# A change to a kernel

A Trainium2 kernel in raw Bass. Each change is traced through the code before it is run; then its result is given, and at the end why.

## The inputs

From the reference program:

~~~python
D_MODEL = 1024
BATCH = 1
SEQ = 1024
DEPTH = 1
ATT_HEADS = 8
HEAD_DIM = 64
D_ATT = ATT_HEADS * HEAD_DIM
Q_BLOCK = 128
ATT_SCALE = HEAD_DIM ** -0.5
FORGET_BIAS_MEAN = 2.0
D_CONV = 256
CONV_WIDTH = 31
POOL_WINDOWS = (2, 4, 8, 16)
N_POOL = len(POOL_WINDOWS)
POOL_GROUP = 64
D_POOL = N_POOL * POOL_GROUP
D_MIX = D_ATT + D_CONV + D_POOL
D_IN = 3 * D_ATT + ATT_HEADS + 2 * D_CONV + D_POOL
D_FF = 2816
FFN_CONV_WIDTH = 3
EPS = 1e-6
NEG = -1e30
DA_HEADS = 4
DA_QK = DA_HEADS * 2 * HEAD_DIM
DA_V = DA_HEADS * 2 * HEAD_DIM
NA_HEADS = 8
NA_W = NA_HEADS * HEAD_DIM
GRID_W = 64
NA_ROWS = 8
NA_COLS = 16
D_FF_2 = int(math.ceil(8 * D_MODEL / 3 / 256) * 256)
IN_COLS = 2 * DA_QK + DA_V + 3 * NA_W + 2 * D_MODEL
NEG_2 = -1e30
_drawn_inputs = setup_inputs
def setup_inputs(seed=0):
    out = dict(first_inputs(seed))
    for name, value in second_inputs(seed + 1).items():
        if name != "x":
            out[name + "_2"] = value
    return out
def setup_inputs(seed=0):
    import zlib
    import numpy as np
    out = dict(_drawn_inputs(seed))
    spreads = {}
    factors = {'norm1_g': 2.802,
     'q_norm_g': 8.0,
     'k_norm_g': 8.0,
     'conv_ln_g': 12.213,
     'conv_ln_b': 11.513,
     'norm2_g': 3.092,
     'lambda_q1_2': 8.0,
     'subln_w_2': 23.155,
     'rpb_2': 25.915,
     'post_mix_w_2': 19.899,
     'pre_ffn_w_2': 13.922,
     'post_ffn_w_2': 27.422,
     'conv_dw_b': 4.28}
    for name, (base, spread) in spreads.items():
        noise = np.random.default_rng([zlib.crc32(name.encode()), seed]).standard_normal(out[name].shape)
        drawn = base * np.exp(spread * noise) if base else spread * noise
        out[name] = __import__('jax').numpy.asarray(drawn.astype(out[name].dtype))
    for name, factor in factors.items():
        out[name] = (out[name] * factor).astype(out[name].dtype)
    return out
~~~

## The kernel

This version passes the check below. Parts that the changes do not touch are left out, as marked.

~~~python
from collections import namedtuple
from contextlib import ExitStack
import numpy as np
import concourse.bass as bass
from concourse import mybir
F32 = mybir.dt.float32
F32R = mybir.dt.float32r
ALU = mybir.AluOpType
ACT = mybir.ActivationFunctionType
P = 128
NTOK = 1024
NT = 8
EPS = 1e-6
NEG = -1e30
NFF = 22
# ... lines 16 to 27 left out
C_ID, C_MASK, C_ONE, C_BLK, C_INV, C_EPS, C_IW, C_SEL = 0, 128, 256, 384, 386, 418, 419, 424
NCST = 432
HALF = [slice(0, 512), slice(512, 1024)]
# ... lines 31 to 44 left out
def weight_tiles():
# ... lines 46 to 60 left out
    t += [("wa", n, 512) for n in range(NT)]
    t += [("wb", n, 512) for n in range(NT)]
# ... lines 63 to 70 left out
TILE = {(name, key): s for s, (name, key, _) in enumerate(TILES)}
# ... lines 72 to 76 left out
    for s, (name, key, _) in enumerate(TILES):
# ... lines 78 to 88 left out
EVENTS = gemm_events()
GEM = {ev: n + 1 for n, ev in enumerate(EVENTS)}
GEM_END = [max(n for (s, _), n in GEM.items() if s == t) for t in range(len(TILES))]
LOW = {}
def low_engines():
    count = {"d": 0, "p": 0}
    g0, wb0 = TILE["w2in", ("g", 0)], TILE["wb", 0]
# ... lines 96 to 98 left out
        LOW[s] = (on, count[on])
low_engines()
SEMAPHORES = """
    aev apo bev bh bl bqs brc brn brv brw bsph bspl bsq bst bvt cc cuc cum dcst dcum dev dg0 dg1 dinv dld0 dld1
    dld2 dld3 dnck0 dnck1 dpl0 dpl1 dqs0 dqs1 dsp0 dsp1 dsp2 dsp3 dstk0 dstk1 dstk2 dsum dtab0 dtab1 dum dx2
# ... lines 104 to 111 stand in the diff
    def __init__(self, queue, ins):
        self.queue, self.ins = queue, ins
    def then_inc(self, sem, n=1):
        self.ins.then_inc(sem, n)
        self.queue.counted(sem, n)
class Queue:
    def __init__(self, e):
        self.e, self.met, self.count, self.own = e, {}, {}, None
    def wait_ge(self, sem, n):
        if n > 0 and self.met.get(id(sem), 0) < n:
            self.met[id(sem)] = n
            self.e.wait_ge(sem, n)
# ... lines 124 to 129 left out
    def act(self, out, in_, func, **kw):
        return Issued(self, self.e.activation(out, in_, func, **kw))
    def tt(self, out, a, b, op):
        return Issued(self, self.e.tensor_tensor(out, a, b, op))
    def stt(self, out, a, s, b, op0, op1):
        return Issued(self, self.e.scalar_tensor_tensor(out=out, in0=a, scalar=s, in1=b, op0=op0, op1=op1))
    def ts(self, out, a, s1, s2, op0, op1=None):
        if s2 is None:
            return Issued(self, self.e.tensor_scalar(out, a, s1, None, op0))
        return Issued(self, self.e.tensor_scalar(out, a, s1, s2, op0, op1))
    def negmax(self, out, a, b, low, scale=1.0):
        return Issued(self, self.e.tensor_tensor_reduce(out=out, in0=a, in1=b, scale=-scale, scalar=3.0e38, op0=ALU.add,
                                                        op1=ALU.min, accum_out=low))
    def dot(self, out, a, b, total):
        return Issued(self, self.e.tensor_tensor_reduce(out=out, in0=a, in1=b, scale=1.0, scalar=0.0, op0=ALU.mult,
# ... lines 145 to 157 left out
    def dma(self, out, in_):
        out, in_ = [x.bitcast(F32) if x.dtype == F32R else x for x in (out, in_)]
        return Issued(self, self.e.dma_start(out, in_))
class Area:
    def __init__(self, nc, lo, hi):
        self.nc, self.lo, self.at, self.hi = nc, lo, lo, hi
    def get(self, name, shape, dt=F32):
        size = int(np.prod(shape[1:])) * 4
        Area.made += 1
        t = self.nc.alloc_sbuf_tensor_at(f"{name}_{Area.made}", list(shape), dt, offset=self.at)
# ... lines 168 to 171 left out
class Program:
    def __init__(self, nc, io, ctx):
        self.nc, self.io, self.S = nc, io, Sems(*[ctx.enter_context(nc.semaphore("s_" + n)) for n in SEMAPHORES])
        full = Area(nc, BASE, TOP)
        self.vec = full.get("vec", [P, NVEC])
        self.cst = full.get("cst", [P, NCST])
# ... lines 178 to 183 left out
        self.wh = full.get("wh", [P, 2, 1024], F32R)
# ... lines 185 to 189 left out
        self.ident = self.cst[:, C_ID:C_ID + 128]
        self.ones = self.cst[:, C_ONE:C_ONE + 128]
        self.epsc = self.cst[:, C_EPS:C_EPS + 1]
        self.blk = self.cst[:, C_BLK:C_BLK + 2]
# ... lines 194 to 206 left out
        self.scolN = small[:, 16:32]
# ... lines 208 to 228 left out
        w.at = mark
# ... lines 230 to 234 left out
        w.at = nacc_end + 7 * 4096
# ... lines 236 to 238 left out
        w.at = mark
# ... lines 240 to 258 left out
        w.at = mark
        self.cv1 = [w.get("cv", [P, NTOK]) for _ in range(2)]
        w.at = fmark
# ... lines 262 to 269 left out
        w.at = gap_lo + 26 * 1024
# ... lines 271 to 278 left out
        self.gt = [gap.get("gt", [P, NTOK]) for _ in range(2)]
        last = Area(nc, tab_lo, TOP)
        mid = Area(nc, va_lo, pt_hi)
        self.tabS = [last.get("tabS", [P, 1664]), mid.get("tabS", [P, 1664])]
        self.mcN = last.get("mc", [P, 128], F32R)
# ... lines 284 to 289 stand in the diff
        self.XT = [mid.get("XT", [P, 512]) for _ in range(4)]
        self.sqh = mid.get("sqh", [P, 512])
        self.YSN = [mid.get("YS", [P, NTOK]) for _ in range(2)]
        self.RBN = mid.get("RBc", [P, NTOK])
        a, b, c = self.stk2
        self.qk3 = [(c[0], c[1]), (a[1], a[2]), (b[0], b[1])]
        self.km3 = [(c[2], a[0]), (b[2], qm1)]
# ... lines 297 to 300 left out
        w.at = lo + 76 * 1024
        self.ga = [w.get("ga", [P, NTOK]) for _ in range(8)]
        w.at = mark
# ... lines 304 to 307 left out
        self.sqT = [self.sq3[0][:, c] for c in HALF]
        late = [Area(nc, at, at + 4096).get("wt", [P, 1024], F32R) for at in (w.at - 12288, w.at - 4096)]
        w.at = lo + 4096
# ... lines 311 to 314 left out
        places = [(late[0][:, :], late[1][:, :])] + [(self.UH2[:, i, :], self.UL2[:, i, :]) for i in (4, 5)]
        places.append((self.wh[:, LAST8 % 2, :], self.wl[:, LAST8 % 2, :]))
        self.wlast = [(h[:, c], l[:, c]) for h, l in places for c in HALF]
# ... lines 318 to 323 left out
    def w_load(self, q, s):
        name, key, w = TILES[s]
        if s >= 2:
            q.wait_ge(self.S.wlP if LOW[s - 2][0] == "p" else self.S.wlD, LOW[s - 2][1])
# ... lines 328 to 333 left out
    def w_halves(self, s):
        if s >= LAST8:
            return self.wlast[s - LAST8]
        return self.wh[:, s % 2, 0:TILES[s][2]], self.wl[:, s % 2, 0:TILES[s][2]]
    def w_freed(self, q, s):
        if s >= LAST8:
            q.wait_ge(self.S.gem, GEM_END[TILE["down2", (3, 7)] if s < LAST8 + 6 else LAST8 - 2])
        elif s >= 2:
            q.wait_ge(self.S.gem, GEM_END[s - 2])
    def w_high(self, q, s):
        w = TILES[s][2]
        q.wait_ge(self.S.raw0 if s % 2 == 0 else self.S.raw1, 16 * (s // 2 + 1))
        self.w_freed(q, s)
        q.act(self.w_halves(s)[0], self.raw[:, s % 2, 0:w], ACT.Copy).then_inc(self.S.wh)
    def w_low(self, q, s):
        w = TILES[s][2]
        h, l = self.w_halves(s)
        q.wait_ge(self.S.wh, s + 1)
        q.tt(l, self.raw[:, s % 2, 0:w], f32(h), ALU.subtract).then_inc(self.S.wlP if LOW[s][0] == "p" else self.S.wlD)
    def w_ready(self, q, s):
        q.wait_ge(self.S.wlP if LOW[s][0] == "p" else self.S.wlD, LOW[s][1])
        return self.w_halves(s)
    def half_product(self, q, s, hi, lo, nk, half, b, m=P, ready=None, ks=None, first=True, last=True, aside=None):
        h, l = self.w_ready(q, s)
        out, c = self.bank(b)[0:m, :], HALF[half]
        ks = list(range(nk)) if ks is None else ks
# ... lines 360 to 368 left out
        if last:
            t.then_inc(self.S.gem)
            assert q.count[id(self.S.gem)] == GEM[s, half if (s, half) in GEM else 0]
    def product(self, q, s, hi, lo, nk, pr, m=P, ready=None, ks=None, aside=None):
        for half in range(2):
            self.half_product(q, s, hi, lo, nk, half, 2 * pr + half, m, ready, ks, True, True, aside)
# ... lines 375 to 378 left out
    def norm_sqrt(self, q, n, w):
        q.wait_ge(self.S.nst, n)
        q.wait_ge(self.S.nrc, n - 1)
        q.act(self.scol[:, 0:w], self.bank(7)[:, 0:w], ACT.Sqrt, bias=self.epsc, scale=1.0 / 1024).then_inc(self.S.nsq)
# ... lines 383 to 385 left out
    def norm_rows(self, q, n, col, t0, t1):
        q.wait_ge(self.S.nrc, n)
        for t in range(t0, t1):
            i = q.mm(self.pair(2)[:, t * 128:t * 128 + 128], col[:, t - t0:t - t0 + 1].to_broadcast([P, P]), self.ident,
# ... lines 390 to 418 left out
    def turned(self, b, w):
# ... lines 420 to 423 left out
    def turned_copy(self, q, pt, n, c, w, q0, tail):
        q.wait_ge(self.S.tr, n + 1)
        q.wait_ge(self.S.pv, tail)
        out = pt[:, c:c + w, q0:q0 + 128]
        if n % 2 == 0:
            q.act(out, self.turned(4, w), ACT.Copy).then_inc(self.S.pta)
        else:
            q.copy(out, self.turned(5, w)).then_inc(self.S.ptd)
    def value_part(self, q, sweep, kc, acts, b0, free, s, between=None):
        h, l = self.w_ready(q, s)
        for t in range(4):
# ... lines 435 to 448 left out
            if kc == 3 or t == 3:
                i.then_inc(self.S.gem)
# ... lines 451 to 467 left out
    def a_done(self, q, name):
        q.wait_ge(self.S.gem, GEM[self.a_tile(name), 1])
    def pe_a(self, q):
        S = self.S
        q.wait_ge(S.dcst, 32)
        def win(name, m=P, n=None):
# ... lines 474 to 479 left out
            self.product(q, self.a_tile(name), self.Ah, self.Al, 8, self.a_pair(name), m, lambda k: q.wait_ge(S.xl, k + 1),
# ... lines 481 to 510 left out
        q.wait_ge(S.xacc, 7)
# ... lines 512 to 537 left out
        for kc in range(4):
            if kc == 1:
                q.wait_ge(S.tap, 62)
                q.wait_ge(S.vt, 4)
# ... lines 542 to 574 left out
    def act_a(self, q):
        S = self.S
        q.wait_ge(S.dcst, 32)
        q.act(self.idR[:, :], self.ident, ACT.Copy).then_inc(S.idr)
        q.act(self.maskR[:, :], self.cst[:, C_MASK:C_MASK + 128], ACT.Copy).then_inc(S.idr)
        for k in range(NT):
            x = self.xin[k % 3][:, :]
            q.wait_ge(self.dld(k % 3), 16 * (k // 3 + 1))
            q.act(self.Ah[k], x, ACT.Copy, scale=self.V("g1", k)).then_inc(S.xh)
            if k == 0:
                self.w_high(q, 0)
                q.act(self.acc1[:, :], x, ACT.Square).then_inc(S.xs)
            else:
                q.wait_ge(S.xacc, k - 2)
                q.act(self.sq1[k % 2][:, :], x, ACT.Square).then_inc(S.xs)
        q.wait_ge(S.dsp0, 16)
        q.wait_ge(S.dsp1, 16)
# ... lines 592 to 607 left out
        def scale_root(n):
            q.wait_ge(S.qst, n + 1)
            q.wait_ge(S.qrc, n)
            q.act(self.scol[:, 0:16], self.bank(7)[:, 0:16], ACT.Sqrt, bias=self.epsc, scale=1.0 / 64).then_inc(S.qsqrt)
# ... lines 612 to 617 left out
        def pool_out(n):
            q.wait_ge(S.po, n + 1)
            q.act(self.pout[n][:, :], self.pair(self.a_pair(f"po{n}")), ACT.Copy, scale=self.V("psc", n)).then_inc(S.apo)
        def value(tok):
            s = TILE["wv", (tok // 4, 3)]
            q.wait_ge(S.gem, GEM[s, tok % 4])
            q.wait_ge(S.po, 2)
            q.act(self.V1[:, tok, :, 1:65], self.bank(tok).rearrange("p (h d) -> p h d", d=64), ACT.Copy,
                  scale=self.rc8[:, tok:tok + 1]).then_inc(S.vt)
# ... lines 627 to 638 left out
        q.act(e1, e1, ACT.Exp, scale=-1.0).then_inc(S.fga)
# ... lines 640 to 685 left out
        for j in range(2):
            q.wait_ge(S.lny, j + 1)
            q.act(self.cacc[j][:, :], self.cacc[j][:, :], ACT.Silu, bias=self.V("lnb", j),
                  scale=self.V("lng", j)).then_inc(S.lnc2)
# ... lines 690 to 706 left out
        S = self.S
# ... lines 708 to 866 left out
        S = self.S
# ... lines 868 to 879 left out
        after = {7: [0], 8: [1], 9: [2], 12: [3], 13: [4], 14: [5], 16: [6], 18: [7]}
# ... lines 881 to 892 left out
        S = self.S
# ... lines 894 to 922 left out
        S = self.S
# ... lines 924 to 940 left out
        S = self.S
# ... lines 942 to 946 left out
        S = self.S
# ... lines 948 to 955 left out
        S = self.S
# ... lines 957 to 963 left out
    def max_rows(self, q, h):
        S = self.S
# ... lines 966 to 968 left out
        shape = [64, 8, 128]
        rows = self.bank(4)[64:128, 0:128].unsqueeze(1).to_broadcast(shape)
        sel = self.cst[64:128, C_SEL:C_SEL + 8].unsqueeze(2).to_broadcast(shape)
        q.tt(qm[64:128, :].rearrange("p (b t) -> p b t", t=128), rows, sel, ALU.mult).then_inc(S.qmr)
    def pe_att1(self, q):
        S = self.S
# ... lines 975 to 1013 left out
        S = self.S
# ... lines 1015 to 1042 left out
        S = self.S
# ... lines 1044 to 1077 left out
    def pool_att1(self, q):
        S = self.S
        q.wait_ge(S.gem, GEM_END[TILE["pw", 1]])
        q.memset(f32(self.stk1[2][2][:, :]), 1.0).then_inc(S.kone)
        for h in range(8):
            a = 64 * (h % 2)
            row = 64 - h % 2
# ... lines 1085 to 1097 left out
        S = self.S
# ... lines 1099 to 1123 left out
        S = self.S
# ... lines 1125 to 1139 left out
        S = self.S
# ... lines 1141 to 1158 left out
        S = self.S
# ... lines 1160 to 1178 left out
        S = self.S
# ... lines 1180 to 1184 left out
        S = self.S
# ... lines 1186 to 1195 left out
        part, i = step
# ... lines 1197 to 1207 left out
        S = self.S
# ... lines 1209 to 1240 left out
    def act_ff1(self, q):
        S = self.S
        def evac(x):
# ... lines 1244 to 1254 left out
            elif part == "v":
                q.wait_ge(S.uev, 2 * i + 2)
                q.wait_ge(S.ul, i)
                q.act(self.cv1[1][:, :], self.ub[1][:, 2:2 + NTOK], ACT.Copy,
                      scale=self.V("fdw", 3 * (NFF + i) + 2)).then_inc(S.ucv)
# ... lines 1260 to 1289 left out
        S = self.S
# ... lines 1291 to 1346 left out
        S = self.S
# ... lines 1348 to 1362 left out
        S = self.S
# ... lines 1364 to 1372 left out
        for part in range(2):
# ... lines 1374 to 1388 left out
    def act_proj2(self, q):
        S = self.S
# ... lines 1391 to 1401 left out
        for tag, sweep, kc in self.SWEEPS2:
            s = TILE["w2v", (tag, sweep, kc)]
            self.w_high(q, s + 1)
            for t in range(4 if kc == 3 else 0):
# ... lines 1406 to 1409 left out
                sc = self.rc8[:, tok:tok + 1]
                if tag == "b":
                    q.act(self.VB[:, tok, :, 1:65], self.bank(tok).rearrange("p (h d) -> p h d", d=64), ACT.Copy,
                          scale=sc).then_inc(S.bvt)
# ... lines 1414 to 1417 left out
    def dve_proj2(self, q):
        S = self.S
        for n, key in enumerate(self.PROJ2):
# ... lines 1421 to 1428 left out
            scale = {"qa": 0.125 * 4.0 ** key[1], "qb": 0.125}
# ... lines 1430 to 1438 left out
        at = VEC["lam"][0]
# ... lines 1440 to 1450 left out
        S = self.S
# ... lines 1452 to 1458 left out
        S = self.S
# ... lines 1460 to 1471 left out
    def gate_steps(self, q, u, k0, k1):
        S = self.S
        n, half = u // 2, u % 2
# ... lines 1475 to 1483 left out
        if k1 == 8:
            i.then_inc(S.gem)
            assert q.count[id(S.gem)] == GEM[s, half]
    def pe_att2(self, q):
        S = self.S
        def score(u):
            h, i = u // 8, u % 8
            for c in range(2):
# ... lines 1492 to 1495 left out
                self.scores(q, self.stk2[g % 3], i * 128, 0, NTOK, c).then_inc(S.sc)
# ... lines 1497 to 1501 left out
        def value(w):
# ... lines 1503 to 1505 left out
            q.wait_ge(S.ya, w)
# ... lines 1507 to 1509 left out
            m.then_inc(S.pv)
# ... lines 1511 to 1521 left out
    def act_att2(self, q):
        S = self.S
        def exps(u):
            for c in range(2):
# ... lines 1526 to 1529 left out
                q.act(p, p, ACT.Exp, bias=m[:, 0:1], scale=-1.0, accum_out=total).then_inc(S.ex)
        def copied(w):
            q.wait_ge(S.pv, w + 1)
            q.wait_ge(S.dqs0, 256)
            q.wait_ge(S.dqs1, 256)
            q.wait_ge((S.dya0, S.dya1)[w % 2], 16 * (w // 2))
            q.act(self.y2[w % 2][:, :], self.bank(6)[:, 0:256], ACT.Copy).then_inc(S.ya)
        def copies(u):
            self.turned_copy(q, self.PT2, self.CN2 + 2 * u, 0, 4, u % 2 * 128, u // 2)
        def gate_half(u):
            n, half = u // 2, u % 2
            q.wait_ge(S.gem, GEM[TILE["w2in", ("g", n)], half])
            q.wait_ge(S.dqs1, 256)
            q.wait_ge((S.dg0, S.dg1)[n % 2], 16 * (n // 2))
            q.act(self.gt[n % 2][:, HALF[half]], self.bank(7), ACT.Copy).then_inc(S.gtc)
# ... lines 1545 to 1563 left out
    def dve_att2(self, q):
        S = self.S
        def maxes(u):
            h, i = u // 8, u % 8
            for c in range(2):
                j = u % 2 * 2 + c
                m, at = self.mxc[:, 4 * j:4 * j + 4], 896 - 128 * i
                q.wait_ge(S.sc, 64 + 2 * u + c + 1)
# ... lines 1572 to 1603 left out
    def pool_att2(self, q):
        S = self.S
        for u in range(32):
# ... lines 1607 to 1612 left out
            q.tt(gt[:, HALF[half]], gt[:, HALF[half]], self.RB[:, HALF[half]], ALU.mult).then_inc(S.gtm)
# ... lines 1614 to 1616 left out
            if u == 26:
                q.wait_ge(S.sc, 112)
                q.memset(f32(self.km3[0][0][:, :]), 1.0).then_inc(S.kone)
        q.wait_ge(S.sc, 128)
        q.memset(f32(self.km3[1][0][:, :]), 1.0).then_inc(S.kone)
    def sp_att2(self, q):
        S = self.S
        def y_store(w):
            q.wait_ge(S.ya, w + 1)
            cols = slice(256 * (w % 4), 256 * (w % 4) + 256)
            q.dma(self.io["s_ya"][w // 4, :, cols], self.y2[w % 2][:, :]).then_inc((S.dya0, S.dya1)[w % 2], 16)
        for u in range(32):
            h, i = (u + 1) // 8, (u + 1) % 8
            if i == 7:
                q.wait_ge(S.dqs0, 256)
                q.wait_ge(S.dqs1, 256)
                for c in range(2):
                    g = 2 * h + c + 3
                    q.wait_ge(S.sc, 64 + 2 * (u + 1) + c + 1)
# ... lines 1636 to 1668 left out
        at = []
# ... lines 1670 to 1675 left out
    def na_qk(self, q, h):
        S = self.S
        q.wait_ge(S.dqs0, 256)
        q.wait_ge(S.dqs1, 256)
        q.wait_ge(S.sc, (112, 127, 128)[min(h, 2)])
        if h > 2:
            q.wait_ge(S.tsc, 64 + 12 * (h - 2))
# ... lines 1683 to 1689 left out
        S = self.S
        q.wait_ge((S.dstk0, S.dstk1, S.dstk2)[h % 3], (576, 576, 384)[h % 3] + 96 * (h // 3) + (64 if part == 1 else 96))
    def na_km(self, q, h):
        S = self.S
        self.na_loaded(q, h, 1)
        q.wait_ge(S.kone, 4 + min(h, 1))
        q.wait_ge(S.sc, 128)
        if h == 1:
            q.wait_ge(S.pv, 16)
        if h > 1:
            q.wait_ge(S.tsc, 64 + 12 * (h - 1))
        (kl, qm), sem, (t, r) = self.km3[h % 2], (S.dstk0, S.dstk1, S.dstk2)[h % 3], (h // 2, 64 * (h % 2))
# ... lines 1702 to 1705 left out
        S = self.S
        q.wait_ge((S.dtab0, S.dtab1)[h % 2], (16 if h % 2 == 0 else 0) + 32 * (h // 2) + 16 * part)
    def na_tab(self, q, h):
        S = self.S
        q.wait_ge(S.mx, 128 + 8 * (h - 1) if h > 1 else 128)
        if h == 1:
            q.wait_ge(S.pv, 16)
# ... lines 1713 to 1716 left out
        S = self.S
# ... lines 1718 to 1725 left out
    def na_behind(n):
        g, r = n // 6, n % 6
        unit = n + 4 if n < 12 else 4 * g + 8 + r if r < 4 and g < 14 else None
        halved = {4: 1, 8: 2, 12: 3}[n] if n in (4, 8, 12) else g + 2 if r == 4 and 2 <= g < 14 else None
        turned = {4: 1, 9: 2, 12: 3}[n] if n in (4, 9, 12) else g + 2 if r == 5 and 2 <= g < 14 else None
        rows = {5: 1, 10: 2, 13: 3}[n] if n in (5, 10, 13) else g + 1 if r == 1 and 3 <= g < 15 else None
        return unit, halved, turned, rows
    def na_turned(self, g):
        return self.bank((4, 5, 4, 4)[g] if g < 4 else 4 + (g + 1) % 2)
    def wa_out(self, a):
        return self.bank(2 if a == 14 else 3)
    def pe_na(self, q):
        S = self.S
        places = self.branch_places()
        def unit(u):
# ... lines 1741 to 1745 left out
            if u >= 4:
                q.wait_ge(S.gtc, 32)
                q.wait_ge(S.ya, 16)
# ... lines 1749 to 1753 left out
            i.then_inc(S.sc)
        def rows(g):
            q.wait_ge(S.mhl, 18 + 2 * g + 2)
            q.wait_ge(S.mx, 128 + 4 * g + 4)
            self.turned_wait(q, self.CN2 + 62)
            self.turned_wait(q, self.CN2 + 63)
            q.wait_ge(S.qmr, 8 + g)
            q.wait_ge(S.tyc, 8 + (g - 2 if g >= 4 else 1 if g > 1 else 0))
            q.transpose(self.na_turned(g)[:, 0:128], f32(self.mcN[:, :]), self.ident).then_inc(S.mtr)
        def step(n):
            h, c, kb, cols, _ = self.na_step(n)
            (qt, kh), (kl, qm) = self.qk3[h % 3], self.km3[h % 2]
            self.na_loaded(q, h, 2)
            q.wait_ge(S.qmr, 8 + 2 * h + c + 1)
# ... lines 1768 to 1773 left out
            q.mm(out, kl[:, ks], qm[:, at], False, True).then_inc(S.tsc)
        def value(n):
# ... lines 1776 to 1780 left out
            q.wait_ge(S.vone, 2)
            q.wait_ge(S.qmr, 8 + (g + 1 if g < 2 else min(g + 2, 16)))
            q.wait_ge(S.tyc, 8 + g - 1)
            q.mm(self.bank(4 + g % 2)[:, cols], v[:, at:at + 128], self.XT[n % 4][:, cols], n % 6 == 0,
                 n % 6 == 5).then_inc(S.tpv)
        def branch(place):
            for part, a, b in places[place]:
# ... lines 1788 to 1795 left out
                if part == "rows":
                    q.wait_ge(S.brc, a + 1)
                    q.wait_ge(S.brn, 2 * a + b)
                    for t in range(4):
                        c = 48 + 8 * a + 4 * b + t
                        i = q.mm(self.bank(3)[:, t * 128:t * 128 + 128], self.rcols[:, c:c + 1].to_broadcast([P, P]),
                                 self.ident, True, True)
                    i.then_inc(S.brw)
                if part == "wa":
                    n, half, k = a // 2, a % 2, b
                    s = TILE["wa", n]
# ... lines 1807 to 1813 stand in the diff
                    q.mm(out, h[:, ws], self.Ah[k][:, HALF[half]], k == 0, False)
                    q.mm(out, h[:, ws], self.Al[k][:, HALF[half]], False, False)
                    i = q.mm(out, l[:, ws], self.Ah[k][:, HALF[half]], False, k == 3)
                    if k == 3:
                        i.then_inc(S.gem)
                        assert q.count[id(S.gem)] == GEM[s, half]
# ... lines 1820 to 1823 left out
        rows(0)
        for n in range(99):
            u, _, g, _ = self.na_behind(n)
            if n < 96:
                step(n)
                if u is not None:
# ... lines 1830 to 1833 left out
            if n < 96:
                branch(2 * n + 1)
                if g is not None:
                    rows(g)
        branch(192)
    def act_na(self, q):
        S = self.S
        places = self.branch_places()
# ... lines 1842 to 1845 left out
        def taken(g):
            h, c = g // 2, g % 2
            q.wait_ge(S.tpv, 64 + 6 * g + 6)
            q.wait_ge(S.pv, 16)
            q.wait_ge(S.dg1, 128)
            q.wait_ge(S.yn, 8 + h - 1)
            q.wait_ge(S.dsum, 32 * (8 + h) - 48)
            q.act(self.YSN[h % 2][:, HALF[c]], self.bank(4 + c), ACT.Copy).then_inc(S.tyc)
        def high(tl):
            q.wait_ge(S.yn, 8 + 2 * tl + 2)
            q.act(self.Ah[4 + tl], self.RBN[:, :], ACT.Copy).then_inc(S.mxh)
        def branch(place):
            for part, a, b in places[place]:
                yb = self.yba[a % 2]
                if part == "square":
                    q.wait_ge((S.dsp0, S.dsp1)[a % 2], 32 + 16 * (a // 2))
                    q.wait_ge(S.dg0, 128)
                    q.wait_ge(S.bst, 2 * a + b)
                    q.act(self.sqh[:, :], yb[:, HALF[b]], ACT.Square).then_inc(S.bsq)
                if part == "root":
                    q.wait_ge(S.brv, a + 1)
                    q.wait_ge(S.brc, a)
                    q.act(self.sd, self.e2, ACT.Sqrt).then_inc(S.bqs)
                if part == "split":
                    q.wait_ge(S.brn, 2 * a + 2)
# ... lines 1871 to 1888 stand in the diff
        places = self.branch_places()
        def unit(u):
            h, j = u // 8, u % 8
            _, nb, c0 = self.na_geo(j)
            q.wait_ge(S.sc, 128 + u + 1)
# ... lines 1894 to 1898 left out
        def halves(g):
            c, at = 4 * (g % 2), 8 * (g // 2 % 2) + 4 * (g % 2)
            m = self.mlowN[:, at:at + 4]
            q.wait_ge(S.mx, 128 + 4 * g + 4)
            q.wait_ge(S.mhl, 18 + 2 * g)
            q.wait_ge(S.mtr, 8 + g)
# ... lines 1905 to 1921 stand in the diff
            self.na_tabled(q, h, 2)
            q.wait_ge(S.tpv, 64 + n - 3)
            q.wait_ge(S.dya0, 128)
            q.wait_ge(S.dya1, 128)
            q.wait_ge(S.dg0, 128)
# ... lines 1927 to 1929 left out
        def inverse(h):
            q.wait_ge(S.dsum, 32 * (8 + h) + 32)
            q.wait_ge(S.dinv, 32 * (8 + h) - 16)
            q.recip(self.scolN[:, 8:16], self.scolN[:, 0:8]).then_inc(S.yrc)
        def share(h):
            a = 64 * (h % 2)
            q.wait_ge(S.dinv, 32 * (8 + h) + 32)
            q.wait_ge(S.tyc, 8 + 2 * h + 2)
            y = self.RBN[a:a + 64, :]
            q.tt(y, self.YSN[h % 2][a:a + 64, :], y, ALU.mult).then_inc(S.yn)
# ... lines 1940 to 1950 stand in the diff
                if part == "root":
                    q.wait_ge(S.bst, 2 * a + 2)
                    s0 = self.s0[:, 8 * a:8 * a + 8]
                    q.wait_own()
                    q.stt(self.e2, s0, EPS, s0, ALU.mult, ALU.mult).then_inc(S.step)
# ... lines 1956 to 1959 left out
                    q.recip(self.rcols[:, 48 + 8 * a:56 + 8 * a], self.sd).then_inc(S.brc)
                if part == "rows":
                    q.wait_ge(S.brw, 2 * a + b + 1)
                    yh = yb[:, HALF[b]]
                    q.stt(yh, yh, self.lt[:, 6:7], self.bank(3), ALU.mult, ALU.mult).then_inc(S.brn)
# ... lines 1965 to 1987 stand in the diff
            if n >= 30 and n % 12 == 6:
                share((n - 30) // 12)
# ... lines 1990 to 2041 stand in the diff
        def y_load(h):
            q.wait_ge(S.dya0, 32 * (h + 1))
            q.wait_ge(S.dya1, 32 * (h + 1))
            q.wait_ge(S.gtm, 32)
            q.wait_ge(S.pv, 16)
            q.wait_ge(S.bspl, h - 1)
            q.dma(self.yba[h % 2][:, :], self.io["s_ya"][h, :, :]).then_inc((S.dsp0, S.dsp1)[h % 2], 16)
        def g_load(v):
            n, half = v // 2, v % 2
            q.wait_ge((S.dg0, S.dg1)[n % 2], 128)
            q.wait_ge(S.bspl, 4)
            q.wait_ge((S.dyw0, S.dyw1)[half], 16 * n)
            q.dma(self.gab[half], self.io["s_g"][n, :, HALF[half]]).then_inc((S.dsp0, S.dsp1)[half], 16)
        def branch(place):
            for part, a, b in places[place]:
# ... lines 2057 to 2062 left out
                if part == "wa":
                    n, half, k = a // 2, a % 2, b
                    if half == 0 and k == 2:
                        self.w_load(q, TILE["wa", n] + 3)
# ... lines 2067 to 2086 left out
    def load8(self, i):
        S = self.S
        return (S.dld0, S.dld1, S.dld2, S.dld3, S.dsp0, S.dsp1, S.dsp2, S.dsp3)[i], self.LD[i]
    def pe_wb(self, q):
        S = self.S
        s = TILE["wb", 0]
        def piece(n, half, ks, first, last):
            self.half_product(q, s + n, self.Ah[4:8], self.Al[4:8], 4, half, 2 * n + half, P,
# ... lines 2095 to 2101 stand in the diff
            for half in range(2):
                piece(n, half, ([3], [2, 3])[n], False, True)
        for n in range(2, NT):
            q.wait_ge(S.wbe, n - 1)
            self.product(q, s + n, self.Ah[4:8], self.Al[4:8], 4, n % 2)
    def act_wb(self, q):
        S = self.S
        def mixed(n):
# ... lines 2110 to 2117 stand in the diff
        S = self.S
        def mixed(n):
            q.wait_ge(S.wbh, n + 1)
            q.tt(self.ML[:, n, :], self.ga[2 * (n % 4)][:, :], f32(self.MH[:, n, :]), ALU.subtract).then_inc(S.wbl)
# ... lines 2122 to 2128 stand in the diff
            q.tt(b, self.pair(n % 2), b, ALU.mult).then_inc(S.wbe)
            if n == 7:
                sem, base = self.load8(i)
                q.wait_ge(sem, base + 32)
                q.wait_ge(S.wba, 7)
                q.wait_own()
                q.tt(a, a, b, ALU.add).then_inc(S.wba)
# ... lines 2136 to 2138 left out
    def pool_wb(self, q):
        S = self.S
        for n in range(7):
            i = n % 4
            sem, base = self.load8(i)
            q.wait_ge(S.wbe, n + 1)
            q.wait_ge(sem, base + 16 * (n // 4 + 1))
            q.tt(self.ga[2 * i][:, :], self.ga[2 * i][:, :], self.ga[2 * i + 1][:, :], ALU.add).then_inc(S.wba)
    def sp_wb(self, q):
        S = self.S
        def load(n):
# ... lines 2150 to 2152 left out
            q.wait_ge(S.wsm, 16)
            q.wait_ge(S.dinv, 32 * 16)
            q.wait_ge(S.dyw0, 16 * (n + 1))
            q.wait_ge(S.dyw1, 16 * (n + 1))
            q.wait_ge(S.wbl, n - 3)
            q.dma(self.ga[2 * i][:, :], self.io["s_yaw"][n, :, :]).then_inc(self.load8(i)[0], 16)
# ... lines 2159 to 2162 left out
        for n in range(NT):
            self.w_load(q, TILE["wb", n] + 3)
            if n + 3 < NT:
                load(n + 3)
    def pe_out2(self, q):
        S = self.S
# ... lines 2169 to 2184 left out
        for half in range(2):
            for n in range(NT):
                x = 8 * half + n
                q.wait_ge(S.wbe, 8)
                q.wait_ge(S.ps, 8 + x - 3)
                self.half_product(q, TILE["w2out", (half, n)], mh, ml, 8, half, (x + 1) % 4, P,
                                  lambda k: q.wait_ge(S.wbl, k + 1), None, True, True, norm4)
        q.wait_ge(S.ps, 24)
        self.half_product(q, g0, self.Ah, self.Al, 8, 0, 0, P, lambda k: q.wait_ge(S.x3l, k + 1), None, True, True, stats5)
        self.half_product(q, u0, self.Ah, self.Al, 8, 0, 2, P, None, None, True, True, rows5)
        for k in range(8):
            for s, b in ((g0, 1), (u0, 3)):
                self.half_product(q, s, self.Ah, self.Al, 8, 1, b, P, lambda k: q.wait_ge(S.x3l, 9 + k), [k], k == 0, k == 7)
    def act_out2(self, q):
        S = self.S
        def rows(half):
            q.wait_ge(S.nrow, 4 + half)
            q.act(self.RB2[:, HALF[half]], self.bank(4 + half), ACT.Copy).then_inc(S.nrb)
        def x3(n, half):
            c = HALF[half]
            q.wait_ge(S.x3a, 8 * half + n + 1)
            q.act(self.Ah[n][:, c], self.YA[:, n, c], ACT.Copy, scale=self.V("preff", n)).then_inc(S.x3h)
            if n == 0:
                q.wait_ge(S.nst, 4 + half)
                q.act(self.acc3[:, c], self.YA[:, n, c], ACT.Square).then_inc(S.xs)
            else:
                q.wait_ge(S.xacc, 7 + 7 * half + n - 2)
                q.act(self.sq3[n % 2][:, c], self.YA[:, n, c], ACT.Square).then_inc(S.xs)
        for half in range(2):
            c = HALF[half]
            for n in range(NT):
# ... lines 2216 to 2218 left out
                self.w_high(q, s + 1)
                if x == 8:
                    self.norm_sqrt(q, 4, 4)
                if x == 9:
                    rows(0)
                q.wait_ge(S.gem, GEM[s, 0])
                q.wait_ge(S.wbl, 8)
                q.act(self.YA[:, n, c], b, ACT.Copy, scale=self.V("post", n)).then_inc(S.wya)
# ... lines 2227 to 2240 left out
    def dve_out2(self, q):
        S = self.S
        def mult(n, half):
            c = HALF[half]
            q.wait_ge(S.nrb, 4 + half)
            q.wait_ge(S.wya, 8 * half + n + 1)
            q.tt(self.YA[:, n, c], self.YA[:, n, c], self.RB2[:, c], ALU.mult).then_inc(S.x3m)
        def add(n, half):
# ... lines 2249 to 2251 left out
            q.wait_ge(S.x3m, 8 * half + n + 1)
            q.tt(y, y, f32(self.Al[n])[:, HALF[half]], ALU.add).then_inc(S.x3a)
        def low(n, half):
            c = HALF[half]
            q.wait_ge(S.x3h, 8 * half + n + 1)
            q.stt(self.Al[n][:, c], self.YA[:, n, c], self.V("preff", n), f32(self.Ah[n])[:, c], ALU.mult,
                  ALU.subtract).then_inc(S.x3l)
        def total(half):
            c = HALF[half]
            q.wait_ge(S.xs, 16 + 8 * half)
            q.wait_ge(S.xacc, 13 + 7 * half)
            q.tt(self.acc3[:, c], self.acc3[:, c], self.sq3[1][:, c], ALU.add).then_inc(S.xacc)
        for half in range(2):
# ... lines 2265 to 2299 left out
    def pool_out2(self, q):
        S = self.S
        def total(n, half):
            c = HALF[half]
            q.wait_ge(S.xs, 8 + 8 * half + n + 1)
            q.wait_ge(S.xacc, 7 + 7 * half + n - 1)
            q.tt(self.acc3[:, c], self.acc3[:, c], self.sq3[n % 2][:, c], ALU.add).then_inc(S.xacc)
        for half in range(2):
# ... lines 2308 to 2318 left out
        S = self.S
        return (S.dstk0, S.dstk1, S.dtab0, S.dtab1)[n % 4], (864, 864, 144, 128)[n % 4]
    def sp_out2(self, q):
        S = self.S
        def x3(n, half):
            sem, _ = self.x3_sem(n)
            q.wait_ge(S.x3a, 8 * half + n + 1)
            q.dma(self.io["s_x3"][n, :, HALF[half]], self.YA[:, n, HALF[half]]).then_inc(sem, 16)
        q.wait_ge(S.gem, GEM_END[TILE["wb", 7]])
# ... lines 2328 to 2330 left out
        for half in range(2):
# ... lines 2332 to 2349 left out
    def f2_evac(self, q, x):
        S = self.S
        ups = sum(isinstance(p, str) for p, _ in self.STEPS2[:x + 1])
        part, i = self.STEPS2[x]
        if isinstance(part, str):
            q.wait_ge(S.uev, 44 + ups)
# ... lines 2356 to 2364 left out
    def pe_ff2(self, q):
        S = self.S
        def norm(half, k):
            if (half, k) == (0, 5):
                q.wait_ge(S.xacc, 21)
# ... lines 2370 to 2374 left out
        for x, step in enumerate(self.STEPS2):
# ... lines 2376 to 2386 left out
            else:
                j0, j1 = CH[i]
                hi, lo = self.u2(j0, j1)
                self.product(q, s, hi, lo, j1 - j0, x % 2, P, lambda k: q.wait_ge(S.ul, 22 + j0 + k + 1))
        hi, lo = self.u2(*CH[4])
        def piece(x, ks):
# ... lines 2393 to 2395 left out
            q.wait_ge(S.uev, 87 if x == 0 else 88)
            q.wait_ge(S.fad, x - 3)
            for k in ks:
                ws = slice(k * P, k * P + P)
                q.wait_ge(S.ul, 41 + k if k < 3 else 44 if g == 0 else 45)
# ... lines 2401 to 2403 left out
            if k == 3:
                t.then_inc(S.gem)
# ... lines 2406 to 2409 left out
        def rows(g):
            q.wait_ge(S.nrc, 7 + g)
            for t in range((GROUPS[g].stop - GROUPS[g].start) // P):
                i = q.mm(self.bank(4 + g)[:, t * P:t * P + P], self.last_col(g)[:, t:t + 1].to_broadcast([P, P]), self.ident,
                         True, True)
            i.then_inc(S.nrow)
# ... lines 2416 to 2429 left out
    def act_ff2(self, q):
        S = self.S
        def evac(x):
            part, i = self.STEPS2[x]
            if part == "g":
                q.wait_ge(S.uev, 44 + 2 * i + 1)
                q.act(self.cv2[i % 2][:, :], self.cv2[i % 2][:, :], ACT.Silu).then_inc(S.usl)
            elif part == "u":
                q.wait_ge(S.umul, 22 + i + 1)
                self.u_slot_free(q, i, "down2", 0)
                q.act(self.UH2[:, i % NU, :], self.cv2[2][:, :], ACT.Copy).then_inc(S.uh)
            elif i == 0:
                n = part[1]
                q.wait_ge(S.gem, GEM[self.f2_tile(self.STEPS2[x]), 1])
# ... lines 2444 to 2471 left out
        for half, c in enumerate(HALF):
# ... lines 2473 to 2483 left out
        S = self.S
# ... lines 2485 to 2538 left out
        for half, c in enumerate(HALF):
# ... lines 2540 to 2546 left out
        for half, c in enumerate(HALF):
# ... lines 2548 to 2577 left out
        S = self.S
# ... lines 2579 to 2600 left out
        S = self.S
# ... lines 2602 to 2624 left out
        for part in (self.pe_a, self.pe_att1, self.pe_out1, self.pe_ff1, self.pe_proj2, self.pe_att2, self.pe_na,
                     self.pe_wb, self.pe_out2, self.pe_ff2):
            part(q)
    def act(self, e):
        q = Queue(e)
        for part in (self.act_a, self.act_att1, self.act_out1, self.act_ff1, self.act_proj2, self.act_att2, self.act_na,
                     self.act_wb, self.act_out2, self.act_ff2):
            part(q)
    def dve(self, e):
        q = Queue(e)
        for part in (self.dve_a, self.dve_att1, self.dve_out1, self.dve_ff1, self.dve_proj2, self.dve_att2, self.dve_na,
                     self.dve_wb, self.dve_out2, self.dve_ff2):
# ... lines 2637 to 2639 left out
        for part in (self.pool_a, self.pool_att1, self.pool_out1, self.pool_ff1, self.pool_proj2, self.pool_att2, self.pool_na,
                     self.pool_wb, self.pool_out2, self.pool_ff2):
# ... lines 2642 to 2644 left out
        for part in (self.sp_a, self.sp_att1, self.sp_out1, self.sp_ff1, self.sp_proj2, self.sp_att2, self.sp_na,
                     self.sp_wb, self.sp_out2, self.sp_ff2):
            part(q)
def build(nc, aps, out):
    io = dict(aps)
    io["out"] = out
    def scratch(name, shape, dt=F32):
        return nc.dram_tensor(name, list(shape), dt, kind="Internal").ap()
# ... lines 2653 to 2688 left out
        self.ap, self.at = ap, at
# ... lines 2690 to 2696 left out
        at, lst = {}, []
# ... lines 2698 to 2736 left out
    for t, at in (("qa", 0), ("ka", 512), ("qb", 1536), ("kb", 2048)):
# ... lines 2738 to 2749 left out
        at, k = VEC[name]
# ... lines 2751 to 2798 left out
    for half in range(2):
# ... lines 2800 to 2823 left out
~~~

## The check

Each version is built for the chip and then run in the instruction-level simulator with its race detector on. The run must end, and the outputs must be finite and agree with the reference within bounds. A version can fail by a data race, a semaphore race, a deadlock, NaN or inf, wrong values, a read of memory that it has not written, or a refusal by the build. The simulator fills memory that was never written with NaN and refuses most reads of bytes that still belong to an earlier tile.

## Change 1, to the kernel above

~~~diff
--- before.py
+++ after.py
@@ -104,8 +104,8 @@
     dya0 dya1 dyw0 dyw1 ex fad fga fgz fmu foD foP fuh fy g2a g2s gem gh gl gtc gtm gts hlh hll hp idr kone lae
     lam lnc2 lnm lnq lnrc lnrow lnsq lnst lnt lny mhl mtr mx mxh mxl nm nrb nrc nrow nsq nst pa ph pl po ps pt
     pta ptd pv pwh pwl pwo qmr qn qrc qrow qsq qsqrt qst raw0 raw1 sc sig step tad tap tex tpv tr tsc tyc ucn
-    ucv uev uh ul umul usl vone vt wba wbe wbh wbl wev wh wlD wlP wsm wya x3a x3h x3l x3m xacc xh xl xs ya yn
-    yrc
+    ucv uev uh ul umul usl vone vt wac wba wbe wbh wbl wev wh wlD wlP wsm wya x3a x3h x3l x3m xacc xh xl xs ya
+    yn yrc
 """.split()
 Sems = namedtuple("Sems", SEMAPHORES)
 class Issued:
@@ -284,6 +284,7 @@
         yb = mid.get("yb", [P, NTOK])
         self.yba = [Area(nc, lo, lo + 4096).get("yb", [P, NTOK]), yb]
         self.gab = [yb[:, 0:512], yb[:, 512:1024]]
+        self.yaw = [self.yba[0][:, c] for c in HALF]
         qm1 = mid.get("stk", [P, NTOK], F32R)
         mid.at = gap_lo
         self.tabT = [mid.get("tabT", [P, 1536]) for _ in range(2)]
@@ -1807,7 +1808,7 @@
                     h, l = self.w_ready(q, s)
                     q.wait_ge(S.brn, 8)
                     q.wait_ge(S.bspl, k + 1)
-                    q.wait_ge(S.wsm, a - (a == 14))
+                    q.wait_ge(S.wac, a - (a == 14))
                     if a == 14:
                         q.wait_ge(S.tad, 96)
                     ws, out = slice(k * P, k * P + P), self.wa_out(a)
@@ -1871,18 +1872,43 @@
                     q.act(self.Ah[a], yb[:, :], ACT.Copy).then_inc(S.bsph)
                 if part == "wa" and a % 2 == 0 and b == 2:
                     self.w_high(q, TILE["wa", a // 2] + 1)
+        def copied(place):
+            for part, a, b in places[place]:
+                if part == "wa" and b == 3:
+                    q.wait_ge(S.gem, GEM[TILE["wa", a // 2], a % 2])
+                    q.wait_ge(S.bspl, 4)
+                    q.wait_ge(S.wsm, a - 1)
+                    q.act(self.yaw[a % 2], self.wa_out(a), ACT.Copy).then_inc(S.wac)
+        def rows(g):
+            h, c = g // 2, g % 2
+            q.wait_ge(S.mtr, 8 + g + 1)
+            q.wait_ge(S.sc, 128)
+            q.wait_ge(S.pv, 16)
+            q.wait_ge(S.tsc, 64 + 12 * (h - 1) if h > 1 else 0)
+            for b in range(4):
+                at = 512 * c + 128 * b
+                i = q.act(self.km3[h % 2][1][64:128, at:at + 128], self.na_turned(g)[64:128, 0:128], ACT.Copy,
+                          scale=self.cst[64:128, C_SEL + 4 * c + b:C_SEL + 4 * c + b + 1])
+            i.then_inc(S.qmr)
         q.wait_ge(S.gem, GEM_END[TILE["w2in", ("g", 15)]])
+        rows(0)
         for n in range(99):
             if n < 96:
                 branch(2 * n)
                 exps(n)
+                copied(2 * n)
+                if self.na_behind(n)[3] is not None:
+                    rows(self.na_behind(n)[3])
             if n >= 8 and n % 6 == 2:
                 taken((n - 8) // 6)
             if n < 96:
                 branch(2 * n + 1)
+                copied(2 * n + 1)
             if n >= 43 and n % 24 == 19:
                 high((n - 43) // 24)
         branch(192)
+        copied(192)
+        self.w_high(q, TILE["wb", 1])
         high(3)
     def dve_na(self, q):
         S = self.S
@@ -1905,17 +1931,6 @@
             q.copy(self.mcN[:, 64 + c:68 + c], m).then_inc(S.mhl)
             q.wait_own()
             q.tt(self.mcN[:, 96 + c:100 + c], m, f32(self.mcN[:, 64 + c:68 + c]), ALU.subtract).then_inc(S.mhl)
-        def rows(g):
-            h, c = g // 2, g % 2
-            q.wait_ge(S.mtr, 8 + g + 1)
-            q.wait_ge(S.sc, 128)
-            q.wait_ge(S.pv, 16)
-            q.wait_ge(S.tsc, 64 + 12 * (h - 1) if h > 1 else 0)
-            shape = [64, 4, 128]
-            turned = self.na_turned(g)[64:128, 0:128].unsqueeze(1).to_broadcast(shape)
-            sel = self.cst[64:128, C_SEL + 4 * c:C_SEL + 4 * c + 4].unsqueeze(2).to_broadcast(shape)
-            q.tt(self.km3[h % 2][1][64:128, HALF[c]].rearrange("p (b t) -> p b t", t=128), turned, sel,
-                 ALU.mult).then_inc(S.qmr)
         def add(n):
             h, _, _, cols, t0 = self.na_step(n)
             q.wait_ge(S.tsc, 64 + n + 1)
@@ -1940,11 +1955,6 @@
         def mixed(tl):
             q.wait_ge(S.mxh, 9 + tl)
             q.tt(self.Al[4 + tl], self.RBN[:, :], f32(self.Ah[4 + tl]), ALU.subtract).then_inc(S.mxl)
-        def product(a):
-            n, half = a // 2, a % 2
-            q.wait_ge(S.gem, GEM[TILE["wa", n], half])
-            q.wait_ge((S.dsp0, S.dsp1)[half], 48 + 16 * (n + 1))
-            q.tt(self.gab[half], self.wa_out(a), self.gab[half], ALU.mult).then_inc(S.wsm)
         def branch(place):
             for part, a, b in places[place]:
                 yb = self.yba[a % 2]
@@ -1965,23 +1975,18 @@
                 if part == "split":
                     q.wait_ge(S.bsph, a + 1)
                     q.tt(self.Al[a], yb[:, :], f32(self.Ah[a]), ALU.subtract).then_inc(S.bspl)
-                if part == "wa" and b == 3:
-                    product(a)
         q.wait_ge(S.mx, 128)
         q.memset(f32(self.mcN[:, :]), 0.0).then_inc(S.mhl)
         for u in range(4):
             unit(u)
         halves(0)
-        rows(0)
         for n in range(96):
-            u, halved, _, g = self.na_behind(n)
+            u, halved, _, _ = self.na_behind(n)
             add(n)
             if u is not None:
                 unit(u)
             if halved is not None:
                 halves(halved)
-            if g is not None:
-                rows(g)
             branch(2 * n)
             if n >= 22 and n % 12 == 10:
                 inverse((n - 22) // 12)
@@ -1990,52 +1995,68 @@
             if n >= 44 and n % 24 == 20:
                 mixed((n - 44) // 24)
             branch(2 * n + 1)
-        product(13)
         self.w_low(q, TILE["wb", 0])
         share(6)
         inverse(7)
-        product(14)
-        product(15)
         share(7)
+        self.w_low(q, TILE["wb", 1])
         mixed(3)
     def pool_na(self, q):
         S = self.S
         places = self.branch_places()
-        def sums(h):
+        def sums(h, part):
             row = 64 - h % 2
-            q.wait_ge(S.tyc, 8 + 2 * h + 2)
-            q.wait_ge(S.yrc, 8 + h)
-            q.dma(self.io["s_sum"][h:h + 1, :], self.YSN[h % 2][row:row + 1, :]).then_inc(S.dsum, 16)
-            q.wait_ge(S.dsum, 32 * (8 + h) + 16)
-            q.dma(self.scolN[:, 0:8], self.io["s_sum"][h:h + 1, :].rearrange("o (p c) -> (o p) c", c=8)).then_inc(S.dsum, 16)
-        def inverses(h):
+            if part == 0:
+                q.wait_ge(S.tyc, 8 + 2 * h + 2)
+                q.wait_ge(S.yrc, 8 + h)
+                q.dma(self.io["s_sum"][h:h + 1, :], self.YSN[h % 2][row:row + 1, :]).then_inc(S.dsum, 16)
+            else:
+                q.wait_ge(S.dsum, 32 * (8 + h) + 16)
+                q.dma(self.scolN[:, 0:8], self.io["s_sum"][h:h + 1, :].rearrange("o (p c) -> (o p) c", c=8)).then_inc(
+                    S.dsum, 16)
+        def inverses(h, part):
             a = 64 * (h % 2)
-            q.wait_ge(S.yrc, 8 + h + 1)
-            q.wait_ge(S.dinv, 32 * (8 + h))
-            q.dma(self.io["s_inv"][h:h + 1, :].rearrange("o (p c) -> (o p) c", c=8), self.scolN[:, 8:16]).then_inc(S.dinv, 16)
-            q.wait_ge(S.dinv, 32 * (8 + h) + 16)
-            q.wait_ge(S.mxl, 8 + h // 2)
-            q.wait_ge(S.pv, 16)
-            q.dma(self.RBN[a:a + 64, :], self.io["s_inv"][h:h + 1, :].to_broadcast([64, NTOK])).then_inc(S.dinv, 16)
+            if part == 0:
+                q.wait_ge(S.yrc, 8 + h + 1)
+                q.wait_ge(S.dinv, 32 * (8 + h))
+                q.dma(self.io["s_inv"][h:h + 1, :].rearrange("o (p c) -> (o p) c", c=8), self.scolN[:, 8:16]).then_inc(
+                    S.dinv, 16)
+            else:
+                q.wait_ge(S.dinv, 32 * (8 + h) + 16)
+                q.wait_ge(S.mxl, 8 + h // 2)
+                q.wait_ge(S.pv, 16)
+                q.dma(self.RBN[a:a + 64, :], self.io["s_inv"][h:h + 1, :].to_broadcast([64, NTOK])).then_inc(S.dinv, 16)
+        def product(a):
+            n, half = a // 2, a % 2
+            q.wait_ge(S.wac, a + 1)
+            q.wait_ge((S.dsp0, S.dsp1)[half], 48 + 16 * (n + 1))
+            q.tt(self.gab[half], self.yaw[half], self.gab[half], ALU.mult).then_inc(S.wsm)
+            q.wait_ge(S.wsm, a + 1)
+            q.dma(self.io["s_yaw"][n, :, HALF[half]], self.gab[half]).then_inc((S.dyw0, S.dyw1)[half], 16)
         def branch(place):
             for part, a, b in places[place]:
                 if part == "wa":
                     n, half, k = a // 2, a % 2, b
                     if half == 0 and k == 2 and n < 7:
                         self.w_low(q, TILE["wa", n] + 1)
-                    if k == 3:
-                        q.wait_ge(S.wsm, a + 1)
-                        q.dma(self.io["s_yaw"][n, :, HALF[half]], self.gab[half]).then_inc((S.dyw0, S.dyw1)[half], 16)
+                    if k == 3 and a < 13:
+                        product(a)
         for n in range(96):
             branch(2 * n)
-            if n >= 15 and n % 12 == 3:
-                sums((n - 15) // 12)
-            if n >= 23 and n % 12 == 11:
-                inverses((n - 23) // 12)
+            if n >= 15 and n % 12 in (3, 5):
+                sums((n - 15) // 12, n % 12 // 5)
+            if n >= 23 and n % 12 in (11, 1):
+                inverses((n - 23) // 12, n % 12 % 11)
             branch(2 * n + 1)
-        sums(7)
-        inverses(7)
+        sums(7, 0)
         branch(192)
+        inverses(6, 1)
+        product(13)
+        sums(7, 1)
+        product(14)
+        inverses(7, 0)
+        inverses(7, 1)
+        product(15)
     def sp_na(self, q):
         S = self.S
         places = self.branch_places()
@@ -2095,7 +2116,7 @@
                               lambda k: q.wait_ge(S.mxl, 9 + k), ks, first, last)
         q.wait_ge(S.tad, 96)
         for n in range(2):
-            q.wait_ge(S.wsm, 16 * n)
+            q.wait_ge(S.wac, 16 * n)
             for half in range(2):
                 piece(n, half, ([0, 1, 2], [0, 1])[n], True, False)
         for n in range(2):
@@ -2110,8 +2131,8 @@
             q.wait_ge(S.wba, n + 1)
             q.act(self.MH[:, n, :], self.ga[2 * (n % 4)][:, :], ACT.Copy).then_inc(S.wbh)
         for n in range(NT):
-            self.w_high(q, TILE["wb", n] + 1)
             if n:
+                self.w_high(q, TILE["wb", n] + 1)
                 mixed(n - 1)
         mixed(7)
     def dve_wb(self, q):
@@ -2122,7 +2143,8 @@
         for n in range(NT):
             i = n % 4
             a, b = self.ga[2 * i][:, :], self.ga[2 * i + 1][:, :]
-            self.w_low(q, TILE["wb", n] + 1)
+            if n:
+                self.w_low(q, TILE["wb", n] + 1)
             sem, base = self.load8(4 + i)
             q.wait_ge(S.gem, GEM[TILE["wb", n], 1])
             q.wait_ge(sem, base + 16 * (n // 4 + 1))
~~~

### Trace

**Step 1. The hunks in order.**
- Semaphores: `wac` is added.
- `self.yaw`: the two 2 KiB halves of `yba[0]`, at `lo..lo+4096`.
- `pe_na`, part `wa`: the bank-reuse wait moves from `wsm` to `wac`.
- `act_na`: `copied(place)` copies bank 3 (bank 2 for a=14) to `yaw` and increments `wac`. `rows(g)` becomes four activations from bank 4/5 into `km3[h%2][1][64:128]`, incrementing `qmr` once. `w_high` of wb 1 moves here.
- `dve_na`: loses `rows` and `product`. Its tail gains `w_low` of wb 1.
- `pool_na`: `sums` and `inverses` are split in two. `product` moves here, reading `yaw`, then storing to `s_yaw`.
- `pe_wb`: the wait becomes `wac` 16. `act_wb` and `dve_wb` skip the wb 1 split at n=0.

**Step 2. Are the new operands legal?** Pool's `q.tt(self.gab[half], self.yaw[half], self.gab[half], ALU.mult)` has three SBUF operands. PSUM's `wa_out` is now read by ACT. The page "PSUM — Partial Sum Buffer" of the Trainium skill bars GpSimd from PSUM, and the new split respects that. ACT's `rows` takes `[64,1]` scale slices on partitions 64..127, matching its input and output. The output slice is `[64,128]` within `[P, NTOK]`. All legal.

**Step 3. Does ACT's `rows` compute the same values?** The removed form wrote block b of half c as turned × sel[4c+b]. Now `at = 512*c + 128*b` with scale column `C_SEL+4c+b`. For g=0: columns 0,128,256,384 with 424..427. For g=15: c=1, columns 512..896 with 428..431, below NCST=432. Same values.

**Step 4. One increment for four activations.** Only the last does `i.then_inc(S.qmr)`. PE needs `qmr` 8+2h+c+1. ScalarE's queue is strict FIFO by the same PSUM page, and an engine-attached update fires on completion. The four writes are disjoint, and by that order the last one's increment stands for all. The earlier eight `qmr` increments come from `max_rows`, apparently on DVE. Can ACT's ninth mix with them? ACT waits `mtr` 9, and PE's transpose for it waits `qmr` 8, so they are ordered.

**Step 5. Bank 4/5 lifetimes.** g=1: transpose into bank 5 at PE n=4, read by ACT at n=5; `value` of g=1 waits `qmr` 10. g=2: bank 4, PE waits `tyc` 9 after `taken(0)` at ACT n=8, transposes at n=9; ACT reads at 10. g=3: bank 4 again at PE n=12, after `qmr` 11; ACT reads at 13; `value(12)` at PE n=15 waits `qmr` 12. For g=9: transpose at n=47 into bank 4, ACT at 49, `value(48)` at 51 waits `qmr` 18. For g=15: ACT n=85, `value(84)` at 87 waits `qmr` 24. No overlap.

**Step 6. Can ACT's `rows` stall the pipeline?** ACT does `exps(n)` first, which depends on `step(n)`. Step n needs rows(n//6). rows(1) at n=5 feeds step 6; rows(2) at 10 feeds step 12; rows(3) at 13 feeds 18; rows(4) at 19 feeds 24; rows(15) at 85 feeds 90. Each precedes its use. The WAR on `qm` keeps `sc` 128, `pv` 16 and `tsc` 64+12(h-1).

**Step 7. What did DVE lose with the waits in `rows`?** `pv` 16 is no longer met on DVE before `add(0)`. `add` still waits `q.wait_ge(S.tsc, 64 + n + 1)`. Attention-2 `value` precedes those matmuls on PE, and the TensorE page states matmuls complete in program order, so `tsc` carries `pv` 16. `halves(g)` waits `mtr` 8+g itself.

**Step 8. `yaw` against the branch use of `yba[0]`.** The last loads there are heads 0 and 2. `copied` waits `bspl` 4, after DVE's split of a=3 and so of a=2. ACT's own read for `Ah` precedes that. Reuse by a waits `wsm` a-1, the increment of product(a-2): a=2 waits 1, a=15 waits 14. Pool reads after `wac` a+1. Some placements around `lo` are left out; the later `MH` write needs `wba`, which Pool issues after product(15), and the ga loads need `wsm` 16.

**Step 9. PSUM bank 3/2.** a=1 waits `wac` 1, so bank 3 is copied. a=14 waits 13 and uses bank 2 behind `tad` 96. a=15 waits 15, covering the copy of 13. In `pe_wb`, banks 2 and 3 wait `wac` 16. DVE's earlier read of bank 3 is closed by `brn` 8.

**Step 10. `gab`.** Pool waits `dsp` 48+16(n+1), multiplies, waits its own `wsm` a+1, stores. `g_load` waits `dyw` 16n before overwriting. Ordered.

**Step 11. Split indices.** `sums`: n=15 gives (0,0), 17 gives (0,1), 87 and 89 give h=6. `inverses`: 23 gives (0,0), 25 gives (0,1), 83 and 85 give h=5, 95 gives (6,0). (6,1) is issued after the loop. DVE `inverse(h)` at 22+12h follows Pool 17+12h; `share(h)` at 30+12h follows 25+12h. Does `inverses(2,1)` at n=49 get `mxl` 9? `mixed(0)` is at DVE n=44. Counts on `dinv` and `dsum` stay serial: each part 1 waits for part 0.

**Step 12. The tail, as a possible cycle.** ACT: taken(15) needs PE's values, then branch(192) high-splits wb 0 after a=13, then the copies 13, 14, 15. Copy 15 needs `wsm` 14, product(13). Pool: sums(7,0) needs `tyc` 24 and `yrc` 15 (DVE n=94). inverses(6,1) needs `mxl` 11 (DVE n=92). product(13) needs `wac` 14, available without product(13). sums(7,1), product(14) with `wac` 15, then inverses(7,0), which needs DVE inverse(7). DVE: `w_low` wb 0, share(6) after inverses(6,1), inverse(7) after sums(7,1), share(7) after inverses(7,1). No arrow returns. SP's places are left out in part; its printed waits, `dyw1` 112 for g_load(15) and wb 0's low split for the wb 2 load, are both supplied without it.

**Step 13. The wb 1 weights.** ACT's `w_high` waits the end of wa 7, a=15, already implied by its copy. DVE's `w_low` waits `wh`, and comes after share(7), which ACT's `high(3)` needs. ACT reaches `w_high` before `high(3)`, so neither blocks. The n=0 calls are gone on both sides, so each tile is split once and in order.

**Step 14. Weighing.** No fault found. The riskiest new access is ACT's write of `yaw` over `yba[0]`, closed by `q.wait_ge(S.bspl, 4)` and `q.wait_ge(S.wsm, a - 1)`. Next is the single `qmr` increment, closed by ScalarE's FIFO. Residual doubt lies in the hidden places list and layout. The forecast is a pass.

Verdict before the run: it passes the check (chance of passing: 84 in 100).

### Result

The version passed the check. It also gave the right result on a Trainium2 chip.

## Why change 1 passed

A near version deadlocked:

~~~text
DeadlockException: Deadlock detected!
simulate(): machine quiescent with 41 timeline(s) still parked — deadlock:
  core 0 I-17768: parked on SemWait { wait: SyncWait { sync_type: semaphore, id: 241, ant_name: Some("s_wlD"), wait_mode: sem_ge_imm, wait_value: Some(127), wait_reg: None }, receive_overhead_ns: 29 }
  core 0 I-17786:
~~~

From that version to this one:

~~~diff
--- before.py
+++ after.py
@@ -2051,4 +2051,5 @@
         sums(7, 0)
         branch(192)
+        inverses(6, 1)
         product(13)
         sums(7, 1)
~~~

The easiest place to break is the Pool tail, where the halves of `inverses` are issued by separate calls. The loop's last trip, n=95, calls only `inverses(6, 0)`, which brings `dinv` to 32·14+16 = 464. `inverses(6, 1)` must be written by hand after the loop. It fills `RBN` for head 6 and brings `dinv` to 480.

DVE's `share(6)` waits `q.wait_ge(S.dinv, 32 * (8 + h) + 32)`, which is 480. The near version lacks that one line. There `share(6)` parks, and behind it on DVE stand `inverse(7)`, `share(7)` and `self.w_low(q, TILE["wb", 1])`. Pool runs on to `inverses(7, 0)`, which waits `yrc` 16 from `inverse(7)`, so nothing else can raise `dinv`.

The message shows a timeline parked on `s_wlD` at 127. That is likely a consumer of a weight low half that DVE never made; the `LOW` table is left out, so the tile is not pinned.

In the passing version Pool issues it before `product(13)`. Its own needs, `mxl` 11 from `mixed(2)` at n=92 and `dinv` 464, are met without the tail. The deciding rule comes from the code: an in-order queue stops at a wait whose increment is never issued. The near version on a chip: not run.

The trace in hindsight. The forecast was right. Step 11 decided it with "(6,1) is issued after the loop", and step 12 placed `share(6)` after `inverses(6,1)` and found no returning arrow. Recomputed, the loop trips, `mxl` 11, `yrc` 15, `tyc` 24 and the `rows` schedule hold. Step 12's claim that `branch(192)` splits wb 0 "after a=13" rests on the left-out places list. Step 4's DVE origin of the first eight `qmr` increments and step 8's layout around `lo` also rest on unseen lines. The pass settles these doubts for the simulated schedule, and the chip run gave the right result.

To carry over. When a helper in a software-pipelined loop is split into parts issued on different trips, list the calls of the last trips and check that every trailing part is issued after the loop, before anything on that queue that waits on its effect.
